# A change to a kernel

A Trainium2 kernel in raw Bass. Each change is traced through the code before it is run; then its result is given, and at the end why.

## The inputs

From the reference program:

~~~python
D_MODEL = 1024
BATCH = 1
SEQ = 2048
DEPTH = 1
DEC_BATCH = 1
DEC_SEQ = 64
PAST_LEN = 512
CHUNK = 64
QBLOCK = 128
HEAD_DIM = 64
N_HEADS = (D_MODEL // 2) // HEAD_DIM
N_KV_HEADS = 2
IDX_HEADS = 8
IDX_DIM = 32
TOPK_MAX = 256
MEM_TOKENS = 256
MEM_HEADS = 4
MEM_WIDTH = MEM_HEADS * HEAD_DIM
POOL_WIDTH = D_MODEL // 4
POOL_GROUPS = 4
POOL_WINDOWS = (2, 4, 8, 16)
POOL_HIST = 15
ATTN_WIDTH = N_HEADS * HEAD_DIM
MIX_WIDTH = POOL_WIDTH + ATTN_WIDTH + MEM_WIDTH
D_FF = 2816
CONV_W = 3
ROPE_THETA = 500000.0
ROT_DIM = HEAD_DIM // 4
IDX_ROT_DIM = IDX_DIM // 4
EPS = 1e-6
SPLITS = (POOL_WIDTH, N_HEADS * HEAD_DIM, N_KV_HEADS * HEAD_DIM, N_KV_HEADS * HEAD_DIM,
          IDX_HEADS * IDX_DIM, IDX_DIM, IDX_HEADS, MEM_WIDTH)
IN_WIDTH = sum(SPLITS)
kernel_name = "hybrid_pool_dsa_memory_streaming_step"
~~~

The reference program's inputs, by name, type and shape:

~~~text
x_prompt: float32 [1, 2048, 1024]
x_sample: float32 [1, 64, 1024]
mem_prompt: float32 [1, 256, 1024]
cache_k: float32 [1, 1, 512, 2, 64]
cache_v: float32 [1, 1, 512, 2, 64]
cache_kidx: float32 [1, 1, 512, 32]
cache_mem_k: float32 [1, 1, 256, 4, 64]
cache_mem_v: float32 [1, 1, 256, 4, 64]
state_pool: float32 [1, 1, 15, 256]
state_ffn_conv: float32 [1, 1, 2, 5632]
norm1: float32 [1, 1024]
w_in: float32 [1, 1024, 1576]
q_norm: float32 [1, 64]
k_norm: float32 [1, 64]
pool_w: float32 [1, 4, 64, 64]
pool_scale: float32 [1, 256]
mem_norm: float32 [1, 1024]
w_mem_k: float32 [1, 1024, 256]
w_mem_v: float32 [1, 1024, 256]
mem_q_norm: float32 [1, 64]
mem_k_norm: float32 [1, 64]
w_out: float32 [1, 1024, 1024]
norm2: float32 [1, 1024]
w_up: float32 [1, 1024, 5632]
conv_w: float32 [1, 3, 5632]
conv_b: float32 [1, 5632]
w_down: float32 [1, 2816, 1024]
~~~

## The kernel

This version passes the check below. Parts that the changes do not touch are left out, as marked.

~~~python
import math
import numpy as np
from contextlib import ExitStack
import concourse.bass as bass
import concourse.mybir as mybir
from concourse.alu_op_type import AluOpType as ALU
F32, F32R, I32 = mybir.dt.float32, mybir.dt.float32r, mybir.dt.int32
ACT = mybir.ActivationFunctionType
AX = mybir.AxisListType
P = 128
D, SEQ, TS, PAST = 1024, 2048, 64, 512
ROWS = SEQ + TS
KC = D // P
NB = SEQ // P
HD, NH, NKV = 64, 8, 2
GQ = NH // NKV
IH, ID = 8, 32
MT, MH = 256, 4
# ... lines 19 to 27 left out
LS = PAST + TS
# ... lines 29 to 32 left out
HALVINGS = 8
FAR = 1.0e30
NEVER = 1.0e38
RING = 3
BRACKET = 0.55
# ... lines 38 to 42 left out
    def step(self, instruction):
        instruction.then_inc(self.sem, 1)
        self.done = self.done + 1
        self.eng.wait_ge(self.sem, self.done)
RSQRT_SEED = 1597463007.0
def rsqrt(dve, st, r, v, t, signal=None):
# ... lines 49 to 61 left out
class Pool_:
    def __init__(self, nc, ctx, tag):
        self.nc, self.ctx, self.tag = nc, ctx, tag
    def sb(self, name, shape, dt=F32):
        return self.ctx.enter_context(self.nc.sbuf_tensor(f"{self.tag}_{name}", shape, dt))
    def ps(self, name, shape, dt=F32):
        return self.ctx.enter_context(self.nc.psum_tensor(f"{self.tag}_{name}", shape, dt))
# ... lines 69 to 77 left out
def phase_memory(nc, t, keep):
    with ExitStack() as ctx:
# ... lines 80 to 103 left out
        def _(sp):
# ... lines 105 to 117 left out
            for dst, src in loads:
                sp.dma_start(dst, src, allow_slow_non_contiguous=len(dst.shape) == 2).then_inc(loaded, 16)
# ... lines 120 to 123 left out
            for i in range(2):
                sp.wait_ge(kv_out, i + 1)
                for n, name in enumerate(("new_mem_k_prompt", "new_mem_v_prompt")):
                    dst = t[name].rearrange("l b (m p) h d -> (l b m) p (h d)", p=P)[i]
                    sp.dma_start(dst, kv[:, i, 256 * n:256 * n + 256]).then_inc(stored, 16)
# ... lines 129 to 136 left out
        def _(act):
# ... lines 138 to 141 left out
            for c in range(KC):
                act.activation(whi[:, c, :], wraw[:, c, :], ACT.Identity, scale=gain[:, c:c + 1]).then_inc(w_hi, 1)
# ... lines 144 to 174 left out
        def _(dve):
# ... lines 176 to 179 left out
            for c in range(KC):
                dve.wait_ge(w_hi, c + 1)
                dve.scalar_tensor_tensor(wlo[:, c, :], wraw[:, c, :], gain[:, c:c + 1], whi[:, c, :].bitcast(F32),
                                         ALU.mult, ALU.subtract).then_inc(w_lo, 1)
# ... lines 184 to 189 left out
            for i in range(2):
                dve.wait_ge(product, i + 1)
                st.step(dve.tensor_scalar(kv[:, i, :], ps_kv[:, i, :], rs[:, i:i + 1], None, ALU.mult))
                keys = kv[:, i, 0:256].rearrange("p (h d) -> p h d", d=HD)
# ... lines 194 to 206 left out
            for g in range(7):
                dve.wait_ge(turned, g + 1)
                src = ps_t[:, g % 2, :].rearrange("p (s n) -> p s n", n=P)
                if g < 4:
                    ins = dve.tensor_copy(keep["mkT"][:, g // 2, :, P * (g % 2):P * (g % 2) + P], src)
                elif g < 6:
                    for j in range(NKV):
                        dst = keep["ksT"][:, j, 256 * (g - 4):256 * (g - 4) + 256].rearrange("p (c n) -> p c n", n=P)
# ... lines 215 to 219 left out
def split_rows(dve, st, out, x, n, signal=None):
# ... lines 221 to 224 left out
def split_index(dve, st, out, x, key, signal=None):
    hi, lo = ((0, 2), (1, 3)) if key else ((0, 1), (2, 3))
    part = lambda n: out[:, :, ID * n:ID * n + ID]
# ... lines 228 to 236 left out
def phase_project(nc, t, keep):
    with ExitStack() as ctx:
# ... lines 239 to 272 left out
        def pipeline(main=None, prepare=None, turn=None, finish=None, root=None, weights=None, loop=None, steps=None):
# ... lines 274 to 276 left out
            def pair(i):
# ... lines 278 to 317 left out
        def _(sp):
            def load_rows(n, u, T):
                sp.dma_start(x[0:T, u, :], xrows("x_prompt", "x_sample", "b (n p) d -> (b n) p d", n, T)).then_inc(x_loaded[u], 16)
            def load_rope(n, u, T):
                if T == P:
                    src = t["rope_table"][0:SEQ].rearrange("(n p) w -> n p w", p=P)[bass.ds(n, 1)].rearrange("n p w -> p (n w)")
                else:
                    src = t["rope_table"][PAST:LS]
                sp.dma_start(rope[0:T, u, :], src).then_inc(rope_loaded[u], 16)
# ... lines 327 to 340 left out
            ):
                sp.dma_start(dst, src, allow_slow_non_contiguous=len(dst.shape) == 2).then_inc(consts, 16)
# ... lines 343 to 385 left out
        def _(act):
            def split_weights():
                act.wait_ge(gain_loaded, 16)
                for c in range(KC):
                    act.wait_ge(w_loaded[c % RAW], 16 * (c // RAW + 1))
                    act.activation(whi[:, c, :], wraw[:, c % RAW, :], ACT.Identity, scale=gain[:, c:c + 1]).then_inc(w_hi, 1)
# ... lines 392 to 400 left out
            def scale(n, u, T, i):
# ... lines 402 to 406 left out
                for g, (a, b) in enumerate(GROUPS):
                    act.wait_ge(product, 4 * n + g + 1)
                    act.activation(pr[0:T, u, a:b], ps_g[0:T, g, 0:b - a], ACT.Identity, scale=rs[0:T, u:u + 1]).then_inc(product_read, 1)
            def place(n, u, T, i):
                act.wait_ge(turned_stored, 32 * n)
                for g in (0, 2, 4):
                    act.wait_ge(turned, N_T * n + g + 1)
                    src = ps_t[:, 0, :].rearrange("p (s n) -> p s n", n=P)[:, :, 0:T]
                    act.activation(sT[:, 4 * g:4 * g + 4, 0:T], src, ACT.Copy).then_inc(read_act, 1)
# ... lines 416 to 465 left out
        def _(dve):
# ... lines 467 to 469 left out
            def split_weights():
                for c in range(KC):
                    dve.wait_ge(w_hi, c + 1)
                    dve.scalar_tensor_tensor(wlo[:, c, :], wraw[:, c % RAW, :], gain[:, c:c + 1], whi[:, c, :].bitcast(F32),
                                             ALU.mult, ALU.subtract).then_inc(w_lo, 1)
# ... lines 475 to 489 left out
            def rotate(x1, x2, both, cos, sin, w):
                T, heads, half = x1.shape
# ... lines 492 to 497 left out
            def prepare(n, u, T, i):
# ... lines 499 to 510 left out
                dve.tensor_tensor(heads[:, 0:10, :], row[:, Q0:V0].rearrange("p (h d) -> p h d", d=HD),
                                  rsh[0:T, 0:10].unsqueeze(2).broadcast_to([T, 10, HD]), ALU.mult)
                st.step(dve.tensor_tensor(heads[:, 10:14, :], row[:, QM0:INW].rearrange("p (h d) -> p h d", d=HD),
                                          rsh[0:T, 10:14].unsqueeze(2).broadcast_to([T, 4, HD]), ALU.mult))
# ... lines 515 to 517 left out
                qi = row[:, QI0:WI0].rearrange("p (h d) -> p h d", d=ID)
                rotate(qi[:, :, 0:4], qi[:, :, 4:8], qi[:, :, 0:8], rope[0:T, u, 32:40], rope[0:T, u, 40:48], 8)
                w_at = keep["w8"][0:T, bass.ds(n, 1), :].rearrange("p n h -> p (n h)")
                dve.tensor_scalar(w_at, row[:, WI0:QM0], (IH * ID) ** -0.5, None, ALU.mult).then_inc(heads_ready, 1)
# ... lines 522 to 524 left out
                split_index(dve, st, stack[0:T, SLOT_QI:SLOT_QI + 8, :], qi[:, 0:8, :], key=False)
                split_index(dve, st, stack[0:T, SLOT_KI:SLOT_KI + 1, :], qi[:, 8:9, :], key=True, signal=prepared)
            def place(n, u, T, i):
                dve.wait_ge(turned_stored, 32 * n)
                src = ps_t[:, 1, :].rearrange("p (s n) -> p s n", n=P)[:, :, 0:T]
                for g in (1, 3, 5):
                    k = min(4, NSLOT - 4 * g)
                    dve.wait_ge(turned, N_T * n + g + 1)
                    dve.tensor_copy(sT[:, 4 * g:4 * g + k, 0:T], src[:, 0:k, :]).then_inc(read_dve, 1)
                dve.wait_ge(turned, N_T * n + 8)
                for c in range(2):
                    ins = dve.tensor_scalar(poolT[:, c, 0:T], src[:, c, :], keep["pool_scale"][:, c:c + 1], None, ALU.mult)
# ... lines 537 to 539 left out
            pipeline(prepare=prepare, turn=turn, finish=place, root=rms, weights=split_weights, loop=dve.Fori, steps=st)
def segments(width):
    count = -(-width // 512)
    size = -(-width // count)
    size += size % 2
    return [(a, min(a + size, width)) for a in range(0, width, size)]
# ... lines 546 to 548 left out
        self.T = TS if self.sample else P
# ... lines 550 to 556 left out
BLOCKS = [Rows(n) for n in range(NB + 1)]
def phase_attend(nc, t, keep):
    with ExitStack() as ctx:
        m = Pool_(nc, ctx, "att")
        kT, kiT = m.sb("kT", [P, NKV, SEQ], F32R), m.sb("kiT", [P, SEQ], F32R)
        v = m.sb("v", [P, NB, NKV * HD])
        qi = m.sb("qi", [P, 2, IH, P], F32R)
        qa = m.sb("qa", [P, 2, 12, P], F32R)
        qb = m.sb("qb", [P, 2, 12, P], F32R)
        relu = m.sb("relu", [P, RING, 4, 512])
        scores, work = m.sb("scores", [P, 2, SEQ]), m.sb("work", [P, SEQ])
# ... lines 568 to 581 stand in the diff
        bound, above, place = m.sb("bound", [P, 1]), m.sb("above", [P, 1]), m.sb("place", [P, 1])
        failed, failedT, failures = m.sb("failed", [P, 32]), m.sb("failedT", [P, 32]), m.sb("failures", [P, 1], I32)
        peaks, neg = m.sb("peaks", [P, 2, 1]), m.sb("neg", [P, 2, 12])
        sums, inv = m.sb("sums", [P, 2, 12]), m.sb("inv", [P, 2, 12])
        rows = m.sb("rows", [P, 768])
        rowsT = m.sb("rowsT", [P, 6, P])
        ps_p, ps_o = m.ps("ps_p", [P, 2, 512]), m.ps("ps_o", [P, 512])
        keys_loaded, q_loaded = m.sem("keys_loaded"), [m.sem("q_loaded0"), m.sem("q_loaded1")]
        qi_loaded, index_keys_loaded = [m.sem("qi_loaded0"), m.sem("qi_loaded1")], m.sem("index_keys_loaded")
        tables_loaded = m.sem("tables_loaded")
        raw_scores, relu_ready, paired = m.sem("raw_scores"), m.sem("relu_ready"), m.sem("paired")
        seg_kept, scores_taken, pool_steps = m.sem("seg_kept"), m.sem("scores_taken"), m.sem("pool")
        logits, masked, exp_done = m.sem("logits"), m.sem("masked"), m.sem("exp_done")
        turned, copied, pv_done, rows_ready = m.sem("turned"), [m.sem("copied0"), m.sem("copied1")], m.sem("pv_done"), m.sem("rows_ready")
# ... lines 596 to 598 left out
        NHEADS = NH + 1
        INDEX_LEAD = 3
        SPREAD = (((0,), (1,)), ((2, 3), ()), ((4, 5), ()), ((6, 7), ()), ((8,), (9,)), ((10,), ()), ((11,), ()), ((12,), (13,)))
        segs_before, units_before, groups_before = [0], [0], [0]
        for b in BLOCKS:
            segs_before.append(segs_before[-1] + len(b.segs))
            units_before.append(units_before[-1] + NH * len(b.units) + 1)
            groups_before.append(groups_before[-1] + NH * len(b.groups) + 4)
        def group_index(b, h, g):
            return groups_before[b.n] + (h * len(b.groups) + g if h <= NH else NH * len(b.groups) + 2 + g)
        def bank_reads(index):
            return index % 2, index // 2 + 1
        def last_group(seq):
            b, h = BLOCKS[seq // NHEADS], seq % NHEADS
            return group_index(b, h, (len(b.groups) if h < NH else 2) - 1)
# ... lines 614 to 619 left out
        def index_share(slot):
            b = ahead(BLOCKS[0], (slot + INDEX_LEAD) // NHEADS + 2)
            if b is None:
                return None, []
            total, part = IH * len(b.segs), (slot + INDEX_LEAD) % NHEADS
            return b, list(range(total * part // NHEADS, total * (part + 1) // NHEADS))
        def pick_share(slot):
            b, part = ahead(BLOCKS[0], (slot + 1) // NHEADS + 1), (slot + 1) % NHEADS
            return b, SPREAD[part] if b and part < len(SPREAD) else ((), ())
        def sign_count(b, r):
# ... lines 630 to 635 stand in the diff
            count = len(b.groups) if h < NH else 2
            for g in range(count):
                if g == 2 and exponentials:
                    exponentials()
                    exponentials = None
                if g and between:
                    between(1)
                index = group_index(b, h, g)
                e = index % 2
                act.wait_ge(turned, index + 1)
                if h == 9:
                    tiles, dst = (4, 2)[g], rowsT[:, 4 * g:4 * g + (4, 2)[g], 0:b.T]
                    if b.n:
                        act.wait_ge(stored, 16 * b.n)
                    pieces = [(P, dst, ps_p[:, e, 0:P * tiles])]
                else:
                    seq = NHEADS * b.n + h
                    if seq >= 2:
                        act.wait_ge(pv_done, seq - 1)
                    tiles = b.groups[g] if h < NH else [(0, P)] * 4
                    full = sum(hi - lo == P for lo, hi in tiles)
                    pieces = [(P, pT[:, seq % 2, 4 * g:4 * g + full, 0:b.T], ps_p[:, e, 0:P * full])] if full else []
                    if full < len(tiles):
                        w = tiles[-1][1] - tiles[-1][0]
                        pieces.append((w, pT[0:w, seq % 2, 4 * g + full:4 * g + full + 1, 0:b.T], ps_p[0:w, e, P * full:P * full + P]))
                for w, dst, src in pieces:
                    src = src.rearrange("p (s n) -> p s n", n=P)[:, :, 0:b.T]
                    ins = act.activation(dst, src, ACT.Copy)
# ... lines 664 to 666 left out
            if between:
                between(2 * IH)
        block = ctx.enter_context(nc.Block())
        @block.sync
        def _(sp):
            sT = t["sT"].rearrange("n p (s w) -> s p n w", w=P)
            for n in range(2):
                sp.dma_start(qi[:, n, :, :].bitcast(F32), t["sT"][n].rearrange("p (s w) -> p s w", w=P)[:, SLOT_QI:SLOT_QI + IH, :]).then_inc(qi_loaded[n], 16)
# ... lines 675 to 682 left out
            def load_index(n):
# ... lines 684 to 686 left out
                if n >= 2:
                    sp.wait_ge(raw_scores, IH * segs_before[n - 1])
                src = t["sT"][n].rearrange("p (s w) -> p s w", w=P)
                sp.dma_start(qi[:, u, :, 0:b.T].bitcast(F32), src[:, SLOT_QI:SLOT_QI + IH, 0:b.T]).then_inc(qi_loaded[u], 16)
            def load(b):
# ... lines 692 to 694 left out
                src = t["sT"][b.n].rearrange("p (s w) -> p s w", w=P)
                for a, slot, count in ((0, SLOT_Q, 8), (8, SLOT_QM, 4)):
                    sp.dma_start(qa[:, u, a:a + count, 0:b.T].bitcast(F32), src[:, slot:slot + count, 0:b.T]).then_inc(q_loaded[u], 16)
                    for lo, hi in ((0, HD), (HD, P)):
                        sp.dma_start(qb[lo:hi, u, a:a + count, 0:b.T].bitcast(F32), src[P - hi:P - lo, slot:slot + count, 0:b.T]).then_inc(q_loaded[u], 16)
            load(BLOCKS[0])
            sp.dma_start(halves[:, :], t["halves"]).then_inc(tables_loaded, 16)
            sp.dma_start(places[:, :], t["places"]).then_inc(tables_loaded, 16)
# ... lines 703 to 706 left out
            for b in BLOCKS:
                load_index(b.n + 4)
                for g in range(2):
                    e, count = bank_reads(group_index(b, 9, g))
                    sp.wait_ge(copied[e], count)
# ... lines 712 to 716 left out
        def _(pool):
            st = Steps(pool, pool_steps)
            def weigh(b, s, half):
                w = b.segs[s][1] - b.segs[s][0]
                group = 2 * (segs_before[b.n] + s) + half
                at = relu[0:b.T, group % RING, :, 0:w]
                pool.wait_ge(relu_ready, 4 * group + 4)
                weights = keep["w8"][0:b.T, b.n, 4 * half:4 * half + 4].unsqueeze(2).broadcast_to([b.T, 4, w])
                st.step(pool.tensor_tensor(at, at, weights, ALU.mult))
                return at
            for b in BLOCKS:
                for s, (lo, hi) in enumerate(b.segs):
                    first_four, last_four = weigh(b, s, 0), weigh(b, s, 1)
                    pool.tensor_tensor(last_four, first_four, last_four, ALU.add).then_inc(paired, 1)
                    pool.wait_ge(paired, segs_before[b.n] + s + 1)
                    st.step(pool.tensor_tensor(last_four[:, 0:2], last_four[:, 0:2], last_four[:, 2:4], ALU.add))
                    if s == 0 and b.n >= 2:
                        pool.wait_ge(scores_taken, b.n - 1)
                    pool.tensor_tensor(scores[0:b.T, b.n % 2, lo:hi], last_four[:, 0], last_four[:, 1], ALU.add).then_inc(seg_kept, 1)
            pool.wait_ge(seg_kept, segs_before[-1])
        @block.tensor
        def _(pe):
            def index_pieces(b, numbers):
                for i in numbers:
                    if i == 0:
# ... lines 742 to 757 stand in the diff
                ins.then_inc(logits, 1)
            def segment_logits(b, h, s):
                u, T = b.n % 2, b.T
                keys = keep["ksT"] if b.sample else kT
# ... lines 762 to 770 stand in the diff
                if h == NH:
                    memory_logits(b)
                else:
                    for s in range(min(2, len(b.segs))):
                        segment_logits(b, h, s)
            def turn_group(index, pieces, T):
                e, count = bank_reads(index)
                if count > 1:
                    pe.wait_ge(copied[e], count - 1)
                for i, (src, width) in enumerate(pieces):
                    ins = pe.transpose(ps_p[0:width, e, P * i:P * i + T], src, ident[0:T, 0:T])
                ins.then_inc(turned, 1)
            def head_values(b, h, other, numbers, later):
                u, T = b.n % 2, b.T
                seq = NHEADS * b.n + h
                pe.wait_ge(exp_done, seq + 1)
                if h < NH:
                    groups, src = b.groups, probs[0:T, seq % 3, :]
                else:
                    groups = [[(P * i, P * i + P) for i in range(4 * g, 4 * g + 4)] for g in range(2)]
                    src = probs[0:T, seq % 3, :]
                def turn(g):
                    turn_group(group_index(b, h, g), [(src[:, lo:hi], hi - lo) for lo, hi in groups[g]], T)
                def multiply(g):
                    e, count = bank_reads(group_index(b, h, g))
                    pe.wait_ge(copied[e], count)
                    if g == 0 and h % GQ == 0:
                        pe.wait_ge(rows_ready, 3 * b.n + h // GQ)
                    for i, (lo, hi) in enumerate(groups[g]):
                        k = 4 * g + i
                        if h < NH:
                            values = (keep["vs"] if b.sample else v)[0:hi - lo, k, :]
                            slot, first, last = h % GQ, k == 0, k == len(b.tiles) - 1
                        else:
                            slot, tile = k // 2, k % 2
                            values = keep["mv"][:, 1 if b.sample else 0, tile, P * (slot // 2):P * (slot // 2) + P]
                            first, last = tile == 0, tile == 1
                        ins = pe.matmul(ps_o[0:T, P * slot:P * slot + P], pT[0:hi - lo, seq % 2, k, 0:T], values, start=first, stop=last)
                    return ins
                rest = [(*later, s) for s in range(2, len(later[0].segs))] if later and later[1] < NH else []
                for g in range(min(2, len(groups))):
                    turn(g)
                for g in range(len(groups)):
                    if rest:
                        segment_logits(*rest.pop(0))
                    ins = multiply(g)
                    if g == len(groups) - 1:
                        ins.then_inc(pv_done, 1)
                    if g + 2 < len(groups):
                        turn(g + 2)
                    index_pieces(other, numbers[g:g + 1])
                for segment in rest:
                    segment_logits(*segment)
                index_pieces(other, numbers[len(groups):])
            def rows_turned(b):
                pe.wait_ge(rows_ready, 3 * b.n + 3)
# ... lines 827 to 829 left out
            for b in BLOCKS[0:2]:
                index_pieces(b, range(IH * len(b.segs)))
            pe.wait_ge(keys_loaded, 16 * KEY_LOADS)
            for slot in range(-INDEX_LEAD, 0):
                index_pieces(*index_share(slot))
            for first_heads in heads[0:2]:
                early_logits(*first_heads)
            for i, b, h, _, later in slots():
                if later:
                    early_logits(*later)
                other, numbers = index_share(i)
                index_pieces(other, numbers[0:2])
                if h == 0 and b.n:
                    rows_turned(BLOCKS[b.n - 1])
                head_values(b, h, other, numbers[2:], later)
            rows_turned(BLOCKS[NB])
        @block.scalar
        def _(act):
            def index_relu(b, pieces):
                T = b.T
                for piece in pieces:
                    i, s = IH * segs_before[b.n] + piece, piece // IH
                    lo, hi = b.segs[s]
                    group = i // 4
                    act.wait_ge(raw_scores, i + 1)
# ... lines 855 to 861 stand in the diff
                act.activation(sign_junk[0:T, 0:b.S], scores[0:T, b.n % 2, 0:b.S], ACT.Sign, bias=minus[0:T, r:r + 1],
                               accum_out=signs[0:T, r:r + 1]).then_inc(signs_summed, 1)
            def exponentials(b, h):
                u, T = b.n % 2, b.T
                act.wait_ge(masked, unit_count(b, h + 1, 0) if h < NH else units_before[b.n + 1])
                seq = NHEADS * b.n + h
                if h < NH:
                    row = probs[0:T, seq % 3, 0:b.S]
                    act.activation(row, row, ACT.Exp, bias=neg[0:T, u, h:h + 1], scale=-1.0, accum_out=sums[0:T, u, h:h + 1]).then_inc(exp_done, 1)
                    return
                for mh in range(MH):
                    row = probs[0:T, seq % 3, MT * mh:MT * mh + MT]
                    ins = act.activation(row, row, ACT.Exp, bias=neg[0:T, u, 8 + mh:9 + mh], accum_out=sums[0:T, u, 8 + mh:9 + mh])
                ins.then_inc(exp_done, 1)
            for b in BLOCKS[0:2]:
                index_relu(b, range(IH * len(b.segs)))
# ... lines 878 to 880 left out
            for i, b, h, after, _ in slots():
                if h == 0 and b.n:
                    copy_groups(act, BLOCKS[b.n - 1], 9)
                other, numbers = index_share(i)
                def relu_next(count, other=other or b, numbers=numbers):
                    index_relu(other, numbers[:count])
                    del numbers[:count]
                copy_groups(act, b, h, relu_next, (lambda: exponentials(*after)) if after else None)
                coming, parts = pick_share(i)
                for part in parts[0] + parts[1]:
                    if part % 2 and part < HALVINGS and coming.keep:
                        sum_signs(coming, part + 1)
            copy_groups(act, BLOCKS[NB], 9)
        @block.vector
        def _(dve):
            st = Steps(dve, dve_steps)
            def pick(b, part):
                T, S = b.T, b.S
                row, at, low_work = scores[0:T, b.n % 2, 0:S], mask[0:T, b.n % 2, 0:S], work[0:T, 0:S]
                col = lambda x, i=0: x[0:T, i:i + 1]
                if part == 0:
                    dve.wait_ge(seg_kept, segs_before[b.n + 1])
                    dve.wait_ge(tables_loaded, 16 * TABLE_LOADS)
                if not b.keep:
                    if part == 0:
                        st.step(dve.memset(at, 0.0))
                        dve.memset(mask[0:CHUNK, b.n % 2, S - CHUNK:S], MASKED).then_inc(scores_taken, 1)
                        dve.wait_ge(scores_taken, b.n + 1)
                    return
                if part == 0:
                    dve.memset(failed[:, :], 0.0)
                    dve.memset(col(counts), 0.0)
                    dve.memset(col(mids), FAR)
# ... lines 914 to 919 left out
                    st.step(dve.tensor_scalar(col(sigma).bitcast(I32), col(moments, 1).bitcast(I32), 0.5, SQRT_SEED, ALU.mult, ALU.add))
                    st.step(dve.tensor_scalar(steps[0:T, :], halves[0:T, :], col(sigma), None, ALU.mult))
                    st.step(dve.tensor_scalar(col(mids, 1), col(quantiles, b.n), col(sigma), col(moments), ALU.mult, ALU.add))
                elif part <= HALVINGS:
                    r = part
                    if r % 2:
                        st.step(dve.tensor_scalar(low_work, row, col(mids, r), None, ALU.is_gt, ALU.add, accum_out=col(counts, r)))
                    else:
                        dve.wait_ge(signs_summed, sign_count(b, r))
                        st.step(dve.tensor_scalar(col(counts, r), col(signs, r), 0.5, 0.5 * S, ALU.mult, ALU.add))
                    if r < HALVINGS:
                        st.step(dve.tensor_scalar(col(back), col(counts, r), b.keep - 0.5, col(steps, r - 1), ALU.is_ge, ALU.mult))
                        st.step(dve.tensor_scalar(col(mids, r + 1), col(back), col(steps, r), col(mids, r), ALU.subtract, ALU.add))
                        if r % 2:
# ... lines 934 to 941 stand in the diff
                    st.step(dve.tensor_scalar(col(place), col(above), -1.0, b.keep - 1.0, ALU.mult, ALU.add))
                elif part == HALVINGS + 3:
                    take_next(b, st, 0)
                elif part == HALVINGS + 4:
                    leave_out_rest(b, st)
                    st.step(dve.tensor_scalar(col(failed), col(place), 7.5, None, ALU.is_gt))
                else:
                    with dve.If(failed_rows(st) > 0):
                        more_places(b)
                    dve.memset(idle[:, :], 0.0).then_inc(scores_taken, 1)
                    dve.wait_ge(scores_taken, b.n + 1)
# ... lines 953 to 960 stand in the diff
                for lo, hi in ((0, S - 1), (S - 1, S)):
                    last = dve.tensor_scalar(mask[0:T, b.n % 2, lo:hi], work[0:T, lo:hi], -0.5 * FAR, MASKED, ALU.is_gt, ALU.mult)
                own.step(last)
                if not b.sample:
                    own.step(dve.memset(mask[0:CHUNK, b.n % 2, S - CHUNK:S], MASKED))
            def failed_rows(steps_of):
                steps_of.step(dve.transpose(failedT[:, :], failed[:, :]))
                with nc.allow_low_precision(reason="counts of rows"):
                    steps_of.step(dve.tensor_reduce(failures[:, :], failedT[:, :], AX.X, ALU.add))
                parts = [dve.value_load(failures[q:q + 1, 0:1], min_val=0, max_val=64) for q in range(0, P, 32)]
                return dve.snap(parts[0] + parts[1] + parts[2] + parts[3])
            def more_places(b, starts=(8,), more=(16, 24)):
                own = Steps(dve, tie_steps)
                for start in starts:
                    take_next(b, own, start)
                leave_out_rest(b, own)
                own.step(dve.tensor_scalar(failed[0:b.T, 0:1], place[0:b.T, 0:1], starts[-1] + 7.5, None, ALU.is_gt))
                total = failed_rows(own)
# ... lines 979 to 984 left out
            def take_largest(b):
                T = b.T
                row, at, cur = scores[0:T, b.n % 2, 0:b.S], mask[0:T, b.n % 2, 0:b.S], work[0:T, 0:b.S]
                own = Steps(dve, general_steps)
                own.step(dve.max(top[0:T, :], row))
                own.step(dve.match_replace(cur, top[0:T, :], row, TAKEN))
                rounds = b.keep // 8 - 1
                with dve.Fori(0, rounds) as i:
                    own.done = 2 + 2 * i
                    own.step(dve.max(top[0:T, :], cur))
                    dve.memset(idle[:, :], 0.0)
                    own.step(dve.match_replace(cur, top[0:T, :], cur, TAKEN))
                own.done = 2 + 2 * rounds
                own.step(dve.tensor_scalar(at, cur, TAKEN_BELOW, MASKED, ALU.is_ge, ALU.mult))
                dve.sem_clear(general_steps)
            def mask_logits(b, h, part):
                u, T = b.n % 2, b.T
                first = logit_count(b, h, 0)
                seq = NHEADS * b.n + h
                if part == 0 and seq >= 3:
                    dve.wait_ge(turned, last_group(seq - 3) + 1)
                if h == NH:
# ... lines 1007 to 1016 stand in the diff
                lo, width, count = b.units[part][0][0], b.units[part][0][1] - b.units[part][0][0], len(b.units[part])
                last = part == len(b.units) - 1
# ... lines 1019 to 1026 stand in the diff
                u, T = b.n % 2, b.T
                dve.wait_ge(pv_done, NHEADS * b.n + (GQ * (q + 1) if q < 2 else NHEADS))
                if q == 0 and b.n:
                    dve.wait_ge(turned, groups_before[b.n])
                st.step(dve.reciprocal(inv[0:T, u, 4 * q:4 * q + 4], sums[0:T, u, 4 * q:4 * q + 4]))
                src = ps_o[0:T, :].rearrange("p (h d) -> p h d", d=P)
                dst = rows[0:T, 256 * q:256 * q + 256].rearrange("p (h d) -> p h d", d=HD)
                scale = inv[0:T, u, 4 * q:4 * q + 4].unsqueeze(2).broadcast_to([T, 4, HD])
# ... lines 1035 to 1044 stand in the diff
                mask_logits(*first_heads, 0)
            for i, b, h, _, later in slots():
                if h == 0 and b.n:
                    divide(BLOCKS[b.n - 1], 2)
                if h in (4, 8):
                    divide(b, h // GQ - 1)
                coming, parts = pick_share(i)
                if later:
                    mask_logits(*later, 0)
                for part in parts[0]:
                    pick(coming, part)
                if later:
                    mask_logits(*later, 1)
                for part in parts[1]:
                    pick(coming, part)
            divide(BLOCKS[NB], 2)
HALF = ROWS // 2
NS, SUB = 3, HALF // 3
# ... lines 1063 to 1066 left out
def iterations(eng, body, count, steps=None, peel=1):
    for i in range(peel):
        start = steps.done if steps else 0
        body(i)
    per = steps.done - start if steps else 0
    with eng.Fori(peel, count) as i:
        if steps:
            steps.done = start + (i - (peel - 1)) * per
        body(i)
    if steps:
        steps.done = start + (count - (peel - 1)) * per
# ... lines 1078 to 1080 left out
    for lo, hi in zip(cuts[:-1], cuts[1:]):
# ... lines 1082 to 1086 left out
def phase_mix(nc, t, ch, ident, ones, hT, nhi, nlo, raw_up, up_hi, up_lo, diag):
    with ExitStack() as ctx:
# ... lines 1089 to 1095 left out
        ps_h, ps_n = m.ps("ps_h", [P, 2, NS, 512]), m.ps("ps_n", [P, 512])
        pair = lambda name: [m.sem(f"{name}{u}") for u in range(2)]
# ... lines 1098 to 1104 left out
        def _(sp):
# ... lines 1106 to 1119 left out
            for half in range(2):
                sp.wait_ge(w_lo[half], KC // 2 - early)
                sp.dma_start(raw_up[:, half, :, :], up_columns(t, half, 0)).then_inc(up_loaded[half], 16)
        @block.gpsimd
        def _(pool):
            st = Steps(pool, pool_steps)
            def split(hi, lo, raw, ready):
                st.step(pool.tensor_tensor(hi, raw, ones[:, 0:1].unsqueeze(1).broadcast_to([P, KC, P]), ALU.mult))
                pool.tensor_tensor(lo, raw, hi.bitcast(F32), ALU.subtract).then_inc(ready, 1)
# ... lines 1129 to 1137 left out
            for q in range(4):
                e, half = q // 2, q % 2
                pool.wait_ge(up_loaded[half], 16)
# ... lines 1141 to 1169 left out
        def _(act):
# ... lines 1171 to 1174 left out
            def keep(i):
                for u in range(2):
# ... lines 1177 to 1179 left out
                    src = ps_h[:, u, :, 0:SUB]
                    act.activation(sq[:, u, :].rearrange("p (s n) -> p s n", s=NS), src, ACT.Square)
                    act.activation(hT[:, bass.ds(2 * i + u, 1), :].rearrange("p c (s n) -> p (c s) n", s=NS), src, ACT.Copy).then_inc(kept[u], 1)
            iterations(act, keep, KC // 2)
        @block.vector
        def _(dve):
# ... lines 1186 to 1188 left out
            for k in range(KC):
                dve.wait_ge(mix_hi, k + 1)
                dve.tensor_tensor(nlo[:, k, :], nlo[:, k, :].bitcast(F32), nhi[:, k, :].bitcast(F32), ALU.subtract).then_inc(mix_lo, 1)
            def add(i):
                for u in range(2):
# ... lines 1194 to 1198 left out
                    dve.tensor_tensor(acc[:, :], acc[:, :], sq[:, u, :], ALU.add).then_inc(added[u], 1)
# ... lines 1200 to 1217 left out
def phase_feed(nc, t, ch, ident, ones, hT, nhi, nlo, raw_up, up_hi, up_lo, diag, conv, hist):
    with ExitStack() as ctx:
# ... lines 1220 to 1225 left out
        idle = m.sb("idle", [P, 2])
# ... lines 1227 to 1235 left out
        wide = ps_u[:, 1, :, :].rearrange("p s n -> p (s n)")
# ... lines 1237 to 1242 left out
        def _(sp):
            sp.dma_start(gain[:, :], t["norm2"].rearrange("l (c p) -> p (l c)", p=P), allow_slow_non_contiguous=True).then_inc(gain_loaded, 16)
            def load(it):
                if not first(it):
                    for half in range(2):
                        if not (isinstance(it, int) and it == 1):
                            sp.wait_ge(up_ready, 4 * it - 5 + half)
                        sp.dma_start(raw_up[:, half, :, :], up_columns(t, half, it)).then_inc(raw_loaded[half], 16)
# ... lines 1251 to 1269 left out
        def _(pool):
            st = Steps(pool, pool_steps)
            def split(hi, lo, raw, ready):
                st.step(pool.tensor_tensor(hi, raw, ones[:, 0:1].unsqueeze(1).broadcast_to(list(raw.shape)), ALU.mult))
                pool.tensor_tensor(lo, raw, hi.bitcast(F32), ALU.subtract).then_inc(ready, 1)
# ... lines 1275 to 1280 left out
            def body(it):
                if first(it):
                    return
                for q in range(4):
                    e, half = q // 2, q % 2
                    pool.wait_ge(raw_loaded[half], 16 * it)
# ... lines 1287 to 1290 left out
            for c in range(1, KC, 2):
                pool.wait_ge(n_hi, c + 1)
                pool.tensor_tensor(nlo[:, c, :], gv[:, c % 2, :], nhi[:, c, :].bitcast(F32), ALU.subtract).then_inc(n_lo[1], 1)
# ... lines 1294 to 1302 left out
        def _(pe):
            def unit(it, q):
                half = q % 2
# ... lines 1306 to 1352 left out
        def _(act):
            def body(it):
                act.wait_ge(tap_ready, it + 1)
                for q in range(4):
                    e, half = q // 2, q % 2
# ... lines 1358 to 1369 left out
                    act.activation(gv[:, half, :].rearrange("p (s n) -> p s n", s=NS), ps_u[:, half, :, 0:SUB], ACT.Identity,
                                   scale=taps[:, 4 + half, e:e + 1], bias=taps[:, 6 + half, e:e + 1]).then_inc(based, 1)
# ... lines 1372 to 1389 left out
        def _(dve):
# ... lines 1391 to 1394 left out
            def body(it):
                dve.tensor_copy(taps[:, :, :], conv[:, :, bass.ds(it * 2, 2)]).then_inc(tap_ready, 1)
                dve.wait_ge(tap_ready, it + 1)
                for q in range(4):
                    e, half = q // 2, q % 2
# ... lines 1400 to 1416 left out
                    if half:
# ... lines 1418 to 1421 left out
                        dve.tensor_tensor(a_lo[:, e, :], gv[:, 1, :], a_hi[:, e, :].bitcast(F32), ALU.subtract).then_inc(a_ready, 1)
                        dve.wait_ge(a_ready, 2 * it + e + 1)
            def add(it):
                for j in range(KC * NS):
# ... lines 1426 to 1428 left out
                    dve.tensor_tensor(at, at, ps_d[:, j % 2, 0:SUB], ALU.add).then_inc(partial_read[j % 2], 1)
            dve.wait_ge(gain_loaded, 16)
            dve.wait_ge(spread, 1)
            for c in range(KC):
                if c >= 2:
                    dve.wait_ge(n_lo[c % 2], c // 2)
                dve.scalar_tensor_tensor(gv[:, c % 2, :], hT[:, c, :], gain[:, c:c + 1], wide[:, 0:HALF], ALU.mult, ALU.mult).then_inc(normed, 1)
                if c % 2:
                    dve.wait_ge(n_hi, c)
                    dve.tensor_tensor(nlo[:, c - 1, :], gv[:, 0, :], nhi[:, c - 1, :].bitcast(F32), ALU.subtract).then_inc(n_lo[0], 1)
            for u in range(2):
                dve.memset(idle[:, u:u + 1], 0.0).then_inc(partial_read[u], 1)
            iterations(dve, body, NIT, steps=st)
            add(NIT - 1)
def load_conv(nc, t, ident, ones, conv, hist):
    with ExitStack() as ctx:
        m = Pool_(nc, ctx, "conv")
        FU = 2 * FT
        rows = m.sb("rows", [P, 2, P])
        before = m.sb("before", [2 * FU, P])
        ps = m.ps("ps", [P, 3, 512])
# ... lines 1450 to 1460 left out
        def _(pe):
            pe.wait_ge(loaded, 64)
            for n in range(3):
                src = before[:, :] if n == 2 else rows[0:2 * FU, n, :]
                pe.transpose(ps[:, n, 0:2 * FU], src, ident[0:2 * FU, 0:2 * FU]).then_inc(turned, 1)
        @block.vector
        def _(dve):
            dve.wait_ge(turned, 3)
            for n in range(2):
                dve.tensor_copy(conv[:, 4 * n:4 * n + 4, :].rearrange("p j f -> p (j f)"), ps[:, n, 0:2 * FU]).then_inc(done, 1)
            dve.tensor_copy(hist[1][:, :, :].rearrange("p j f -> p (j f)"), ps[:, 2, 0:2 * FU]).then_inc(done, 1)
# ... lines 1472 to 1474 left out
def store_conv(nc, t, ident, hist):
    with ExitStack() as ctx:
        m = Pool_(nc, ctx, "tail")
        FU = 2 * FT
        rows = m.sb("rows", [2 * FU, 2, P])
        ps = m.ps("ps", [2 * FU, 2, 512])
# ... lines 1481 to 1483 left out
        def _(pe):
            for n in range(2):
                pe.transpose(ps[:, n, 0:P], hist[n][:, :, :].rearrange("p j f -> p (j f)"), ident[:, :]).then_inc(turned, 1)
        @block.vector
        def _(dve):
            dve.wait_ge(turned, 2)
            dve.tensor_copy(rows[:, :, :], ps[:, :, 0:P]).then_inc(kept, 1)
# ... lines 1491 to 1504 left out
def program(nc, t):
    t["sT"] = nc.dram_tensor("scratch_sT", (NB + 1, P, NSLOT * P), F32).ap()
    t["mixT"] = nc.dram_tensor("scratch_mixT", (D, ROWS), F32).ap()
    with ExitStack() as ctx:
        ident = ctx.enter_context(nc.sbuf_tensor("ident", [P, P], F32))
        with ExitStack() as attention:
            k = Pool_(nc, attention, "keep")
            keep = {
# ... lines 1513 to 1515 left out
                "mkT": k.sb("mkT", [P, 2, MH, MT], F32R),
                "mv": k.sb("mv", [P, 2, 2, MH * HD]),
                "w8": k.sb("w8", [P, NB + 1, IH]),
# ... lines 1519 to 1544 left out
    lo, hi = -8.0, 8.0
    for _ in range(60):
        mid = 0.5 * (lo + hi)
        lo, hi = (mid, hi) if 0.5 * (1.0 + math.erf(mid / math.sqrt(2.0))) < share else (lo, mid)
    return lo
def constants():
    f = np.float32
    pos = np.arange(SEQ, dtype=f)[:, None]
    table = []
    for half in (8, 4):
        inv = np.power(f(500000.0), -np.arange(half, dtype=f) / f(half)).astype(f)
        ang = (pos * inv[None]).astype(f).astype(np.float64)
        cos, sin = np.cos(ang).astype(f), np.sin(ang).astype(f)
        table += [cos, cos, -sin, sin]
    s, r = np.arange(P)[:, None], np.arange(P)[None, :]
    band, first, old = [], [], []
    for w in WINDOWS:
        inside = (s <= r) & (s > r - w)
        band.append(inside / f(w) - (s == r))
        first.append(inside / np.minimum(w, r + 1).astype(f) - (s == r))
        old.append(((s - P) > r - w)[96:] / f(w))
    halves = np.broadcast_to(f(BRACKET) * f(0.5) ** np.arange(HALVINGS, dtype=f), (P, HALVINGS))
    quantiles = np.zeros((P, NB + 1), f)
    for n, b in enumerate(BLOCKS):
        for r in range(P):
# ... lines 1570 to 1576 stand in the diff
    import concourse.bacc as bacc
    from concourse.bass_utils import run_bass_kernel_spmd
    nc = bacc.Bacc("TRN2", target_bir_lowering=False, num_devices=1)
    arrays, t = {}, {}
    for name, a in list(inputs.items()) + list(constants().items()):
        a = np.ascontiguousarray(a)
        arrays[f"in_{name}"] = a
        t[name] = nc.dram_tensor(f"in_{name}", a.shape, mybir.dt.from_np(a.dtype), kind="ExternalInput").ap()
# ... lines 1585 to 1589 left out
~~~

## The check

Each version is built for the chip and then run in the instruction-level simulator with its race detector on. The run must end, and the outputs must be finite and agree with the reference within bounds. A version can fail by a data race, a semaphore race, a deadlock, NaN or inf, wrong values, a read of memory that it has not written, or a refusal by the build. The simulator fills memory that was never written with NaN and refuses most reads of bytes that still belong to an earlier tile.

## Change 1, to the kernel above

~~~diff
--- before.py
+++ after.py
@@ -568,14 +568,15 @@
         mask = m.sb("mask", [P, 2, SEQ])
         probs = m.sb("probs", [P, 3, SEQ])
         pT = m.sb("pT", [P, 2, NB, P])
-        top, idle = m.sb("top", [P, 8]), m.sb("idle", [P, 1])
-        mids, counts, steps = m.sb("mids", [P, HALVINGS + 1]), m.sb("counts", [P, HALVINGS + 1]), m.sb("steps", [P, HALVINGS])
-        halves, places = m.sb("halves", [P, HALVINGS]), m.sb("places", [P, 32])
+        firsts, idle = m.sb("firsts", [P, 2, 9]), m.sb("idle", [P, 1])
+        top, beyond = firsts[:, 0, 0:8], firsts[:, 1, :]
+        points, counts, steps = m.sb("points", [P, 2, HALVINGS + 1]), m.sb("counts", [P, HALVINGS + 1]), m.sb("steps", [P, HALVINGS])
+        mids, far, uppers = points[:, 0, :], points[:, 1, :], m.sb("uppers", [P, HALVINGS + 1])
+        halves, places = m.sb("halves", [P, HALVINGS]), m.sb("places", [P, 33])
         wanted = m.sb("wanted", [P, 8])
-        ps_i, ps_l, ps_far = m.ps("ps_i", [P, 2, 512]), m.ps("ps_l", [P, 2, 512]), m.ps("ps_far", [P, 512])
+        ps_i, ps_l = m.ps("ps_i", [P, 512]), m.ps("ps_l", [P, 4, 512])
         stats, moments, sigma = m.sb("stats", [P, 4, 6]), m.sb("moments", [P, 2]), m.sb("sigma", [P, 1])
         quantiles, back = m.sb("quantiles", [P, NB + 1]), m.sb("back", [P, 1])
-        far, beyond = ps_far[:, 0:HALVINGS + 1], ps_far[:, 32:40]
         signs, minus = m.sb("signs", [P, HALVINGS + 1]), m.sb("minus", [P, HALVINGS + 1])
         sign_junk = m.sb("sign_junk", [P, SEQ], mybir.dt.bfloat16)
         point_ready, signs_summed = m.sem("point_ready"), m.sem("signs_summed")
@@ -630,6 +631,9 @@
             return HALVINGS // 2 * (b.n - 2) + r // 2
         def unit_count(b, h, k):
             return units_before[b.n] + h * len(b.units) + k
+        def pair_of(b, h, k):
+            count = unit_count(b, h, k)
+            return 2 * (count % 2), count - 1
         def logit_count(b, h, s):
             return NH * segs_before[b.n] + b.n + h * len(b.segs) + s
         def copy_groups(act, b, h, between=None, exponentials=None):
@@ -742,16 +746,17 @@
                         pe.wait_ge(qi_loaded[b.n % 2], 16 * (b.n // 2 + 1))
                     lo, hi = b.segs[i // IH]
                     count = IH * segs_before[b.n] + i
-                    if count >= 2:
-                        pe.wait_ge(relu_ready, count - 1)
+                    if count:
+                        pe.wait_ge(relu_ready, count)
                     keys = keep["kisT"] if b.sample else kiT
-                    pe.matmul(ps_i[0:b.T, count % 2, 0:hi - lo], qi[:, b.n % 2, i % IH, 0:b.T], keys[:, lo:hi],
+                    pe.matmul(ps_i[0:b.T, 0:hi - lo], qi[:, b.n % 2, i % IH, 0:b.T], keys[:, lo:hi],
                               start=True, stop=True).then_inc(raw_scores, 1)
             def memory_logits(b):
                 u, T = b.n % 2, b.T
-                pe.wait_ge(masked, unit_count(b, NH, 0))
+                pair, read = pair_of(b, NH, 0)
+                pe.wait_ge(masked, read)
                 for mh in range(MH):
-                    out = ps_l[0:T, mh // 2, 256 * (mh % 2):256 * (mh % 2) + 256]
+                    out = ps_l[0:T, pair + mh // 2, 256 * (mh % 2):256 * (mh % 2) + 256]
                     keys = keep["mkT"][:, 1 if b.sample else 0, mh, :]
                     pe.matmul(out, qa[:, u, 8 + mh, 0:T], keys, start=True, stop=False)
                     ins = pe.matmul(out, qb[:, u, 8 + mh, 0:T], keys, start=False, stop=True)
@@ -762,9 +767,10 @@
                 lo, hi = b.segs[s]
                 if h == 0 and s == 0:
                     pe.wait_ge(q_loaded[u], 16 * Q_LOADS * (b.n // 2 + 1))
-                if s % 2 == 0:
-                    pe.wait_ge(masked, unit_count(b, h, s // 2))
-                out = ps_l[0:T, s % 2, 0:hi - lo]
+                pair, read = pair_of(b, h, s // 2)
+                if s % 2 == 0 and read > 0:
+                    pe.wait_ge(masked, read)
+                out = ps_l[0:T, pair + s % 2, 0:hi - lo]
                 pe.matmul(out, qa[:, u, h, 0:T], keys[:, h // GQ, lo:hi], start=True, stop=False)
                 pe.matmul(out, qb[:, u, h, 0:T], keys[:, h // GQ, lo:hi], start=False, stop=True).then_inc(logits, 1)
             def early_logits(b, h):
@@ -855,7 +861,7 @@
                     if i % 4 == 0 and group >= RING:
                         before = group - RING
                         act.wait_ge((paired, seg_kept)[before % 2], before // 2 + 1)
-                    act.activation(relu[0:T, group % RING, i % 4, 0:hi - lo], ps_i[0:T, i % 2, 0:hi - lo], ACT.Relu).then_inc(relu_ready, 1)
+                    act.activation(relu[0:T, group % RING, i % 4, 0:hi - lo], ps_i[0:T, 0:hi - lo], ACT.Relu).then_inc(relu_ready, 1)
             def sum_signs(b, r):
                 T = b.T
                 act.wait_ge(point_ready, sign_count(b, r))
@@ -934,8 +940,8 @@
                             dve.tensor_scalar(col(minus, r + 1), col(mids, r + 1), -1.0, None, ALU.mult).then_inc(point_ready, 1)
                 elif part == HALVINGS + 1:
                     st.step(dve.tensor_scalar(far[0:T, :], counts[0:T, :], b.keep - 0.5, FAR, ALU.is_ge, ALU.mult))
-                    st.step(dve.tensor_tensor(mids[0:T, :], mids[0:T, :], far[0:T, :], ALU.add))
-                    st.step(dve.tensor_reduce(col(bound), mids[0:T, :], AX.X, ALU.min))
+                    st.step(dve.tensor_reduce(uppers[0:T, :], points[0:T, :, :].rearrange("p a n -> p n a"), AX.X, ALU.add))
+                    st.step(dve.tensor_reduce(col(bound), uppers[0:T, :], AX.X, ALU.min))
                     st.step(dve.tensor_scalar(low_work, row, col(bound), None, ALU.is_gt, ALU.add, accum_out=col(above)))
                 elif part == HALVINGS + 2:
                     st.step(dve.scalar_tensor_tensor(low_work, low_work, -FAR, row, ALU.mult, ALU.add))
@@ -953,8 +959,8 @@
             def take_next(b, own, start):
                 T, left = b.T, work[0:b.T, 0:b.S]
                 own.step(dve.max(top[0:T, :], left))
-                own.step(dve.tensor_scalar(beyond[0:T, :], places[0:T, start:start + 8], place[0:T, 0:1], NEVER, ALU.is_gt, ALU.mult))
-                own.step(dve.tensor_tensor(wanted[0:T, :], top[0:T, :], beyond[0:T, :], ALU.subtract))
+                own.step(dve.tensor_scalar(beyond[0:T, :], places[0:T, start:start + 9], place[0:T, 0:1], -NEVER, ALU.is_gt, ALU.mult))
+                own.step(dve.tensor_reduce(wanted[0:T, :], firsts[0:T, :, 0:8].rearrange("p a n -> p n a"), AX.X, ALU.add))
                 own.step(dve.match_replace(left, wanted[0:T, :], left, -FAR))
             def leave_out_rest(b, own):
                 T, S = b.T, b.S
@@ -1007,10 +1013,11 @@
                     if part == 1:
                         return
                     dve.wait_ge(logits, first + 1)
+                    pair, _ = pair_of(b, NH, 0)
                     for half in range(2):
-                        dve.tensor_reduce(neg[0:T, u, 8 + 2 * half:10 + 2 * half], ps_l[0:T, half, :].rearrange("p (h n) -> p h n", n=MT), AX.X, ALU.max,
+                        dve.tensor_reduce(neg[0:T, u, 8 + 2 * half:10 + 2 * half], ps_l[0:T, pair + half, :].rearrange("p (h n) -> p h n", n=MT), AX.X, ALU.max,
                                           negate=True)
-                    dve.tensor_copy(probs[0:T, seq % 3, 0:MH * MT].rearrange("p (a n) -> p a n", a=2), ps_l[0:T, :, :]).then_inc(masked, 1)
+                    dve.tensor_copy(probs[0:T, seq % 3, 0:MH * MT].rearrange("p (a n) -> p a n", a=2), ps_l[0:T, pair:pair + 2, :]).then_inc(masked, 1)
                     return
                 if part >= len(b.units):
                     return
@@ -1019,8 +1026,9 @@
                 if part:
                     dve.wait_ge(masked, unit_count(b, h, part))
                 dve.wait_ge(logits, first + 2 * part + count)
+                pair, _ = pair_of(b, h, part)
                 wide = lambda x: x[:, lo:lo + count * width].rearrange("p (s n) -> p s n", s=count)
-                dve.tensor_tensor_reduce(wide(probs[0:T, seq % 3, :]), ps_l[0:T, 0:count, 0:width], wide(mask[0:T, u, :]), -1.0,
+                dve.tensor_tensor_reduce(wide(probs[0:T, seq % 3, :]), ps_l[0:T, pair:pair + count, 0:width], wide(mask[0:T, u, :]), -1.0,
                                          peaks[0:T, seq % 2, 0:1] if part else 3.0e38, ALU.add, ALU.min,
                                          neg[0:T, u, h:h + 1] if last else peaks[0:T, seq % 2, 0:1]).then_inc(masked, 1)
             def divide(b, q):
@@ -1035,10 +1043,9 @@
                 if q < 2:
                     dve.tensor_tensor(dst, src[:, :, HD * q:HD * q + HD], scale, ALU.mult).then_inc(rows_ready, 1)
                     return
-                for mh in range(MH):
-                    o = HD * (mh % 2)
-                    ins = dve.tensor_tensor(dst[:, mh], src[:, mh, o:o + HD], scale[:, mh], ALU.mult)
-                ins.then_inc(rows_ready, 1)
+                own_half = ps_o[0:T, :].rearrange("p (a c d) -> p a c d", a=2, d=HD)[:, :, 0:4:3, :]
+                by_pair = lambda x: x.rearrange("p (a c) d -> p a c d", a=2)
+                dve.tensor_tensor(by_pair(dst), own_half, by_pair(scale), ALU.mult).then_inc(rows_ready, 1)
             pick(BLOCKS[0], 0)
             pick(BLOCKS[1], 0)
             for first_heads in heads[0:2]:
@@ -1570,7 +1577,7 @@
             seen = b.S - CHUNK if r < CHUNK and not b.sample else b.S
             if b.keep:
                 quantiles[r, n] = normal_quantile(1 - (b.keep - 4.5) / seen)
-    places = np.broadcast_to(np.arange(32, dtype=f), (P, 32))
+    places = np.broadcast_to(np.arange(33, dtype=f), (P, 33))
     return {"halves": halves.astype(f), "quantiles": quantiles, "places": places.astype(f), "rope_table": np.concatenate(table, 1).astype(f), "band": np.array(band, f), "band_first": np.array(first, f),
             "band_old": np.array(old, f)}
 def kernel(**inputs):
~~~

### Trace

1. Hunks in order.
- Allocation: `top`/`beyond` become views of `firsts` [P,2,9]. `mids`/`far` become views of `points` [P,2,9], `uppers` is new, and `places` widens to 33. `ps_i` goes from 2 banks to 1, `ps_l` from 2 to 4, and `ps_far` goes.
- `pair_of` is new: bank pair `2 * (count % 2)`, read count `count - 1`.
- `index_pieces`: the `relu_ready` wait goes from `count - 1` to `count`, on a single `ps_i` bank.
- `memory_logits` and `segment_logits`: banks `pair + ...`, and `masked` wait of `count - 1`.
- `index_relu`: reads the single bank.
- `pick` part 9: a reduce over `points` into `uppers`, then a min.
- `take_next`: 9 columns, sign moved into `-NEVER`, sum by reduce.
- `mask_logits`, memory and segment forms: read from `pair`.
- `divide` for q == 2: four multiplies become one 4-D multiply.
- `places` table: 33 values.

2. PSUM space. Before: 2+2+1 plus `ps_p` 2 and `ps_o` 1 = 8. After: 1+4+2+1 = 8. The Trainium skill's PSUM page gives 8 banks of 2 KiB per partition, so this fits exactly. SBUF growth is tens of bytes per partition.

3. Logit pairs. Can PE overwrite a pair not yet read? Unit 0 uses banks 0-1 with read = -1 (no wait). Unit 1 uses banks 2-3 with read = 0 (no wait). Unit 2 uses banks 0-1 again and waits `masked` >= 1, which unit 0's read raises. Unit c waits c-1, and unit c-2's read is the increment reaching c-1. The memory unit counts one in `units_before` and follows the same rule. Its two reduces precede the copy that increments, on the same strict FIFO engine. DVE computes its pair from the same `pair_of`. A unit's second segment (odd s) relies on the even segment's wait on the same queue. Closed by `pe.wait_ge(masked, read)`.

4. `points`: `counts[0:T,:]` yields `far` on all 9 columns; `mids` is written on all 9 before (column 0 by `memset` FAR, column 1 by `tensor_scalar`, later ones by the r loop). The rearranged reduce sums two values per column, which equals the old add. Each is stepped through `st.step`, so read-after-write is fenced.

5. `take_next`: the old form was top - (gt*NEVER); the new one is top + (gt*-NEVER). The largest start is 24, and 24:33 lies inside 33 columns. `firsts[:,0,8]` is never written; is it read? The reduce takes `firsts[0:T, :, 0:8]`, so no. With top at -1e30 the sum is about -1e38, still finite in fp32.

6. `divide`: `ps_o` row as (a=2, c=4, d=64). Head mh = 2a+j lay at column 128*mh + 64*j. For a=0 these are 0 and 192, i.e. c = 0 and 3; for a=1 they are 256 and 448, i.e. c = 0 and 3. `0:4:3` picks exactly these, and `dst` and `scale` regroup as (2,2). One PSUM input, and the output is in SBUF: legal, values equal.

7. `index_pieces` and the single bank. Piece `count` waits `relu_ready >= count`, so relu `count-1` has finished reading the bank, and the RAW side is closed by `act.wait_ge(raw_scores, i + 1)`. There is no data race. The stronger wait does raise a question: does ACT perform each relu before it needs something PE issues later?

8. Startup. PE runs `index_pieces(b, range(...))` for blocks 0 and 1, and ACT runs `index_relu` over the same ranges first. These alternate one piece at a time, with nothing in between. No cycle here.

9. Main loop, PE in slot i: `index_pieces(other, numbers[0:2])` comes first, then `rows_turned` when h == 0, then `head_values` with `turn(0)`. ACT in slot i: `copy_groups` runs g = 0 without `between`, since the test is `if g and between`, and stops at `act.wait_ge(turned, index + 1)`. The first relu of the slot's share comes only after that copy: `between(1)` at g = 1, or the final `between(2 * IH)`.

10. One-segment shares. Slot 0: (0+3)//9+2 = 2 asks for the block two ahead. With one segment the total is 8 and part 3 gives range(2, 3), one piece. It waits only on relus of earlier slots, which ACT finished in its closing `between(2 * IH)` (up to 16 relus). PE goes on to `turn(0)`, so these slots run.

11. Two-segment shares. The `segs` assignment and `ahead` are left out. Widths must still fit a 512-column bank and SEQ is 2048, so some blocks need at least 2 segments and the last prompt block at least 4. If `ahead` steps by number and S is 128*(n+1), block 4 has S = 640 and 2 segments, total 16. At slot 16, (16+3)//9+2 = 4 and part = 1, giving range(1, 3) = [1, 2]. With `segs_before[4]` = 4, the counts are 33 and 34.

12. Values in that slot. Piece 1 waits `relu_ready >= 33`. Pieces 0 to 32 in global order were relu'd by the end of slot 15, so it passes. Piece 2 waits `relu_ready >= 34`, which is the relu of piece 1. ACT has piece 1 in slot 16's share, behind the copy of slot 16's group 0. That copy waits for `turned` to reach that group's own count. `turned` rises only by `turn_group`, once per group, and slot 16's `turn(0)` stands after piece 2 on PE's queue. PE waits on ACT and ACT waits on PE.

13. Can anything else raise either semaphore? `relu_ready` is incremented only in `index_relu`, on ACT. ACT's calls before slot 16 cover shares of earlier slots only, because both engines use `index_share(i)` with the same i. The left-out lines 664 to 666 follow the copy, so they cannot release a wait in front of it. TensorE pulls only LDWEIGHTS ahead; matmuls, transposes included, stay in program order, and a wait holds the queue. Formerly piece 2 waited for 33, already met, which is why two pieces could be issued first.

14. If the unseen numbering were different, the larger shares still meet this. A 4-segment block has total 32, so every slot's share has at least 3 pieces and `numbers[0:2]` always holds two. The cycle does not depend on timing.

15. Weighing. Bank pairs, the reduce rewrites, the table width and the divide view all close. The certain fault is the circular wait in `index_pieces` at the first share with two pieces, probably slot 16. It is met on every schedule, before any output can be finished. The forecast is a run that stops with PE waiting on `relu_ready` and ACT waiting on `turned`.

Verdict before the run: it deadlocks (chance of passing: 4 in 100).

### Result

The version deadlocked.

~~~text
DeadlockException: Deadlock detected!
simulate(): machine quiescent with 10 timeline(s) still parked — deadlock:
  Core 0: ACT waits for PE, PE waits for ACT.
  The program has branches, so an instruction said to be still to come may never run.
  Core 0: ACT is stuck at I-9287 (EventSemaphore, just before kernel.py:667): att_turned (Sem165) is 19 and must be >= 20. PE I-4032 (Matmult, kernel.py:787) would add 1, but comes 3 instructions after I-4028, where PE is stuck; 384 more instructions would add to it.
  Core 0: PE is stuck at I-4028 (Matmult, kernel.py:752): att_relu_ready (Sem157) is 33 and must be >= 34. ACT I-9295 (Activation, kernel.py:864) would add 1, but comes 6 instructions after I-9287, where ACT is stuck; 302 more instructions would add to it.
  Core 0: SP is stuck at I-3111 (EventSemaphore, just before kernel.py:716): att_copied0 (Sem166) is 10 and must be >= 12. ACT I-9300 (Activation, kernel.py:667) would add 1, but comes 9 instructions after I-9287, where ACT is stuck; 191 more instructions would add to it.
  Core 0: PL is stuck at I-3328 (TensorTensor, kernel.py:729): att_relu_ready (Sem157) is 33 and must be >= 36. ACT I-9295 (Activation, kernel.
~~~

## Trying a fix

Step 12 found it. PE at line 752 has `relu_ready` 33 and needs 34; ACT has `turned` 19 and needs 20. The second of `numbers[0:2]` precedes slot 16's `turn(0)`. One `ps_i` bank allows one piece ahead, so the second must follow `multiply(0)`.

~~~diff
--- before.py
+++ after.py
@@ -845,8 +845,8 @@
                     early_logits(*later)
                 other, numbers = index_share(i)
-                index_pieces(other, numbers[0:2])
+                index_pieces(other, numbers[0:1])
                 if h == 0 and b.n:
                     rows_turned(BLOCKS[b.n - 1])
-                head_values(b, h, other, numbers[2:], later)
+                head_values(b, h, other, numbers[1:], later)
             rows_turned(BLOCKS[NB])
         @block.scalar
~~~

The piece at place g + 1 now follows `multiply(g)` and `turn(g + 2)`. It needs the relu at place g, which ACT reaches after copy g and before copy g + 1, or in the closing `between(2 * IH)`. The first piece needs only relus of earlier slots. Piece order and counts stay. The risk is a second fault in the new views or bank pairs, or an ordering in left-out lines; neither is evident. Chance of passing: 88 in 100.

The patched version passed the check.

The patched version passed, so the circular wait is gone and no second fault showed; it was not run on a chip. The patch cures the fault. It gives up one index product of lead before the slot's first turn, and the single `ps_i` bank stays. "so the second must follow `multiply(0)`" is too strong: following `turn(0)` is what the copy needs. No hunk of the change was run alone.

## Why change 1 failed

The rule is that both queues run in order, which the code and the message show: an instruction that the other engine's awaited step depends on must not stand behind a wait for that step. With two banks the second product waited for one relu fewer, already met. The Trainium skill's page on debugging hangs lists unsatisfiable waits as a hang cause, so a chip would hang too (not run).

The trace in hindsight. The forecast was right, and by the true cause. Steps 11 and 12 decided it. Their slot and segment numbers rested on the left-out `ahead` and `segs`; the message's values settle them.

Step 8 is false in "with nothing in between": `act.wait_ge((paired, seg_kept)[before % 2], before // 2 + 1)` can stand between relus, first at i = 12 (group 3, RING 3). Pool's group 0 and 1 products have by then been fed, so no cycle arises.

Step 13 is false in "cover shares of earlier slots only": ACT also runs `index_relu(b, range(IH * len(b.segs)))` for blocks 0 and 1. Its remark on the left-out lines 664 to 666 holds, since they follow the copy that ACT is waiting to make.

Step 9 is false in "comes first": `early_logits(*later)` stands before `index_pieces` in PE's slot. It does not alter the cycle, since PE got past it. Step 10 credits the relus that slot 0 needs to a closing `between(2 * IH)`, but no `copy_groups` call is printed before slot 0; those relus likely belong to the startup code, partly left out.

Step 2's "tens of bytes" is 116 bytes per partition by the printed shapes (40 for `firsts`, 36 for `points`, 36 for `uppers`, 4 for `places`), which is still small. Step 15 is false in "before any output can be finished": `phase_memory`, which fills the `mkT` that the attention phase reads, already stores `new_mem_k_prompt` and `new_mem_v_prompt`.

The trace named no second fault, and the patched version showed none.

To carry over. When a buffer between two in-order engines loses a slot and its wait rises by one, recount how many items the producer issues before the instruction that its consumer waits for. Do it at the first share that holds more items than the smaller buffer lets the producer issue ahead (here two), not only in the early slots.
